# A change to a kernel

A Trainium2 kernel in Tile. Each change is traced through the code before it is run; then its result is given, and at the end why.

## The inputs

From the reference program:

~~~python
D_MODEL = 1024
BATCH = 1
SEQ = 1024
DEPTH = 1
HEAD_DIM = 64
CONV_CH = 256
CONV_WIDTH = 31
N_Q_HEADS = 12
N_KV_HEADS = 4
Q_PER_KV = N_Q_HEADS // N_KV_HEADS
NSA_WIDTH = N_Q_HEADS * HEAD_DIM
MIX_WIDTH = CONV_CH + NSA_WIDTH
KV_WIDTH = N_KV_HEADS * HEAD_DIM
CMP_LEN = 32
CMP_STRIDE = 16
CMP_HIDDEN = 256
SEL_BLOCK = 64
SEL_TOPK = 8
WINDOW = 512
Q_BLOCK = 64
N_BRANCH = 3
FORCED_BONUS = 1000.0
D_FF = -(-8 * D_MODEL // (3 * 256)) * 256
IN_COLS = 2 * CONV_CH + NSA_WIDTH + 6 * KV_WIDTH + N_BRANCH * N_Q_HEADS
EPS = 1e-6
kernel_name = "hymba_conformer_nsa_alibi_trunk"
_drawn_inputs = setup_inputs
def setup_inputs(seed: int = 0) -> dict:
    key = jax.random.key(seed)
    ks = jax.random.split(key, 20)
    f32 = jnp.float32
    def nrm(k, shape, scale):
        return jax.random.normal(k, shape, f32) * scale
    return {
        "x": nrm(ks[0], (BATCH, SEQ, D_MODEL), 1.0),
        "attn_norm": 1.0 + nrm(ks[1], (DEPTH, D_MODEL), 0.05),
        "w_in": nrm(ks[2], (DEPTH, D_MODEL, IN_COLS), D_MODEL ** -0.5),
        "conv_w": nrm(ks[3], (DEPTH, CONV_WIDTH, CONV_CH), CONV_WIDTH ** -0.5),
        "conv_b": nrm(ks[4], (DEPTH, CONV_CH), 0.01),
        "conv_ln_g": 1.0 + nrm(ks[5], (DEPTH, CONV_CH), 0.05),
        "conv_ln_b": nrm(ks[6], (DEPTH, CONV_CH), 0.01),
        "cmp_k_pe": nrm(ks[7], (DEPTH, CMP_LEN, HEAD_DIM), 0.1),
        "cmp_k_w1": nrm(ks[8], (DEPTH, CMP_LEN, HEAD_DIM, CMP_HIDDEN), (CMP_LEN * HEAD_DIM) ** -0.5),
        "cmp_k_w2": nrm(ks[9], (DEPTH, CMP_HIDDEN, HEAD_DIM), CMP_HIDDEN ** -0.5),
        "cmp_v_pe": nrm(ks[10], (DEPTH, CMP_LEN, HEAD_DIM), 0.1),
        "cmp_v_w1": nrm(ks[11], (DEPTH, CMP_LEN, HEAD_DIM, CMP_HIDDEN), (CMP_LEN * HEAD_DIM) ** -0.5),
        "cmp_v_w2": nrm(ks[12], (DEPTH, CMP_HIDDEN, HEAD_DIM), CMP_HIDDEN ** -0.5),
        "w_out": nrm(ks[13], (DEPTH, MIX_WIDTH, D_MODEL), MIX_WIDTH ** -0.5),
        "ffn_norm": 1.0 + nrm(ks[14], (DEPTH, D_MODEL), 0.05),
        "w_gate_up": nrm(ks[15], (DEPTH, D_MODEL, 2 * D_FF), D_MODEL ** -0.5),
        "w_down": nrm(ks[16], (DEPTH, D_FF, D_MODEL), D_FF ** -0.5),
        "final_norm": 1.0 + nrm(ks[17], (D_MODEL,), 0.05),
    }
def setup_inputs(seed=0):
    import zlib
    import numpy as np
    out = dict(_drawn_inputs(seed))
    spreads = {}
    factors = {'conv_b': 8.0,
     'conv_ln_g': 2.922,
     'conv_ln_b': 21.595,
     'cmp_k_pe': 38.743,
     'cmp_v_pe': 2.899}
    for name, (base, spread) in spreads.items():
        noise = np.random.default_rng([zlib.crc32(name.encode()), seed]).standard_normal(out[name].shape)
        drawn = base * np.exp(spread * noise) if base else spread * noise
        out[name] = jnp.asarray(drawn.astype(out[name].dtype))
    for name, factor in factors.items():
        out[name] = (out[name] * factor).astype(out[name].dtype)
    return out
~~~

## The kernel

This version passes the check below.

~~~python
import math
from contextlib import ExitStack
import numpy as np
import concourse.bass as bass
import concourse.tile as tile
from concourse import mybir
from concourse.masks import make_identity
from concourse._compat import with_exitstack
F32 = mybir.dt.float32
F32R = mybir.dt.float32r
AF = mybir.ActivationFunctionType
ALU = mybir.AluOpType
AX = mybir.AxisListType
PSUM = bass.MemoryType.PSUM
P = 128
T = 1024
DM = 1024
NT = T // P
KT = DM // P
CONV = 256
WIDTH = 31
HEADS = 12
GROUPS = 4
REP = HEADS // GROUPS
HD = 64
DFF = 2816
NF = DFF // P
EPS = 1e-6
SCALE = HD ** -0.5
BIG = 2.0 ** 96
BIG_C = 2.0 ** 104
CLAMP = 2.0 ** 90
FORCED = 1000.0
NEG = -1.0e30
C_Q = 2 * CONV
C_KC = C_Q + HEADS * HD
C_VC = C_KC + 256
C_KS = C_VC + 256
C_VS = C_KS + 256
C_KW = C_VS + 256
C_VW = C_KW + 256
C_G = C_VW + 256
WCH = 1096
def _slopes(n):
    def pow2(m):
        start = 2.0 ** (-8.0 / m)
        return [start ** (i + 1) for i in range(m)]
    c = 2 ** math.floor(math.log2(n))
    s = pow2(n) if c == n else pow2(c) + pow2(2 * c)[0::2][: n - c]
    return [float(v) for v in np.asarray(s, dtype=np.float32)]
SLOPES = _slopes(HEADS)
RATIO_B = 1.2
RATIO_C = 1.0
RATIO_D = 1.3
LEAD_D = -20.0
FIRST_B = 48
CMP_AT = (3, 6, 9, 12, 15, 18, 21, 24, 28, 32, 36, 40)
CMP_LAT = 3
CMP_PRE = 2
LEAD = 7.0
MIXLAT = 6.0
CMP_LAT2 = 2
@with_exitstack
def tile_hymba(ctx: ExitStack, tc, x, attn_norm, w_in, conv_w, conv_b, conv_ln_g, conv_ln_b,
               cmp_k_pe, cmp_k_w1, cmp_k_w2, cmp_v_pe, cmp_v_w1, cmp_v_w2,
               w_out, ffn_norm, w_gate_up, w_down, final_norm, out):
    nc = tc.nc
    dve, act, pool, pe, sp = nc.vector, nc.scalar, nc.gpsimd, nc.tensor, nc.sync
    def open_pool(name, side):
        stack = ExitStack()
        return stack, stack.enter_context(tc.tile_pool(name=name, bufs=1, side=side, reuse_waits="tile"))
    cp = ctx.enter_context(tc.tile_pool(name="const", bufs=1, side="left"))
    wp = ctx.enter_context(tc.tile_pool(name="weights", bufs=3, side="left"))
    ps = ctx.enter_context(tc.tile_pool(name="psum", bufs=4, space=PSUM))
    BANKS = {"s": 2, "t": 2, "o": 2, "z": 2}
    def bank(name, tag="z"):
        return ps.tile([P, 512], F32, tag=tag, name=name, bufs=BANKS[tag])
    q_d = tc.dram_tile([2, HEADS * HD, T], F32, name="q_d")
    ks_d = tc.dram_tile([2, 256, T], F32, name="ks_d")
    kw_d = tc.dram_tile([2, 256, T], F32, name="kw_d")
    vs_d = tc.dram_tile([T, GROUPS, P], F32, name="vs_d")
    vw_d = tc.dram_tile([T, GROUPS, P], F32, name="vw_d")
    mix_d = tc.dram_tile([2, DM, T], F32, name="mix_d")
    hot_d = tc.dram_tile([16, T], F32, name="hot_d")
    bias_d = tc.dram_tile([GROUPS, 16, 512], F32, name="bias_d")
    pc_d = tc.dram_tile([GROUPS, 4, P, 2 * REP * P], F32, name="pc_d")
    ident = cp.tile([P, P], F32, name="ident")
    make_identity(nc, ident)
    mhalf = cp.tile([P, 1], F32, name="mhalf")
    dve.memset(mhalf, -0.5)
    qsc = cp.tile([P, HEADS // 2], F32, name="qsc")
    for h in range(HEADS):
        pool.memset(qsc[(h % 2) * HD:(h % 2 + 1) * HD, h // 2:h // 2 + 1], -SCALE / SLOPES[h])
    gates = cp.tile([P, NT, 36], F32, name="gates")
    kc = cp.tile([P, GROUPS, 2, 64], F32R, name="kc")
    vcs = cp.tile([P, GROUPS, 2, HD], F32R, name="vcs")
    base = cp.tile([P, T + 640], F32, name="base")
    MM = 0.216
    def run(gen):
        for _ in gen:
            pass
    def weave(main, fill, ratio, lead=0.0):
        due = -lead
        for d in main:
            if d < 0:
                return
            due += d * ratio
            while due > 0:
                d2 = next(fill, None)
                if d2 is None:
                    break
                due -= d2
    class Feed:
        def __init__(self, loads, depth=3):
            self.loads, self.out, self.n, self.depth = loads, [], 0, depth
        def ahead(self, upto):
            while len(self.out) < min(upto, len(self.loads)):
                self.out.append(self.loads[len(self.out)]())
        def get(self, held=0):
            self.n += 1
            self.ahead(self.n - held + self.depth - 1)
            return self.out[self.n - 1]
    turn = [0, "z"]
    def acc_bank(name):
        turn[0] += 1
        return bank(name, turn[1][turn[0] % len(turn[1])])
    def load_w(parts, a, b, eng=pool):
        raw = wp.tile([P, WCH], F32, tag="raw", name="w_raw", bufs=2)
        hi = wp.tile([P, WCH], F32R, tag="whi", name="w_hi")
        lo = wp.tile([P, WCH], F32R, tag="wlo", name="w_lo")
        n = a * b
        v = raw[:, :n].rearrange("p (k c) -> p k c", k=a)
        for c, src in parts:
            sp.dma_start(v[:, :, c:c + src.shape[-1]], src.rearrange("(k p) c -> p k c", p=P))
        act.copy(hi[:, :n], raw[:, :n])
        eng.tensor_sub(lo[:, :n], raw[:, :n], hi[:, :n].bitcast(F32))
        return (hi[:, :n].rearrange("p (k c) -> p k c", k=a), lo[:, :n].rearrange("p (k c) -> p k c", k=a))
    def split(hi, lo, src):
        act.copy(hi, src)
        dve.tensor_sub(lo, src, hi.bitcast(F32))
    def norm_rows(dst, src, grow, p, tmp):
        ss = p.tile([P, 1], F32, tag="ss", name="ss", bufs=4)
        act.activation(tmp, src, AF.Square, accum_out=ss)
        rs = p.tile([P, 1], F32, tag="rs", name="rs", bufs=4)
        dve.tensor_scalar(rs, ss, 1.0 / DM, EPS, op0=ALU.mult, op1=ALU.add)
        pool.tensor_tensor(rs, rs, mhalf, op=ALU.pow)
        dve.scalar_tensor_tensor(dst, src, rs, grow, op0=ALU.mult, op1=ALU.mult)
    def transpose_tile(src, hhi, hlo, col, tag="t"):
        for jj in range(2):
            b = bank("tp", tag)
            for k in range(4):
                pe.transpose(b[:, k * P:(k + 1) * P], src[:, (jj * 4 + k) * P:(jj * 4 + k + 1) * P], ident)
            b3 = b.rearrange("p (k t) -> p k t", k=4)
            split(hhi[:, jj * 4:jj * 4 + 4, col:col + P], hlo[:, jj * 4:jj * 4 + 4, col:col + P], b3)
    pq_stack, pq = open_pool("pq", "right")
    p1_stack, p1 = open_pool("p1", "left")
    p2_stack, p2 = open_pool("p2", "left")
    pa_stack, pa = open_pool("pa", "right")
    def a4(name):
        return pa.tile([P, DM], F32, tag="a4", name=name, bufs=3)
    def t3(shape, dt, name, bufs=3):
        return pq.tile(shape, dt, tag=name, name=name, bufs=bufs)
    hhi = [p.tile([P, KT, 512], F32R, name=f"hhi{h}") for h, p in enumerate((pa, p1))]
    hlo = [p.tile([P, KT, 512], F32R, name=f"hlo{h}") for h, p in enumerate((pa, p1))]
    xts = []
    for t in range(NT):
        if t < 4:
            if t % 2 == 0:
                x2 = pa.tile([P, 2, DM], F32, tag="xc", name="xt", bufs=2)
            xts.append(x2[:, t % 2, :])
        elif t < 6:
            if t % 2 == 0:
                x2 = p2.tile([P, 2, DM], F32, tag="y", name="xt")
            xts.append(x2[:, t % 2, :])
        else:
            xts.append(p2.tile([P, DM], F32, tag="cacc", name="xt", bufs=2))
        sp.dma_start(xts[t], x[0, t * P:(t + 1) * P, :])
        if t == 0:
            grow = a4("grow")
            sp.dma_start(grow, attn_norm[0].partition_broadcast(P))
    for t in range(NT):
        xt = xts[t]
        xn = a4("xn")
        norm_rows(xn, xt, grow, pa, xn)
        transpose_tile(xn, hhi[t // 4], hlo[t // 4], (t % 4) * P)
    rows = a4("rows")[:, :P]
    dve.memset(rows, 0.0)
    sp.dma_start(rows[0:62, :], conv_w[0].rearrange("w (a c) -> (w a) c", a=2))
    sp.dma_start(rows[62:64, :], conv_b[0].rearrange("(a c) -> a c", a=2))
    sp.dma_start(rows[64:66, :], conv_ln_g[0].rearrange("(a c) -> a c", a=2))
    sp.dma_start(rows[66:68, :], conv_ln_b[0].rearrange("(a c) -> a c", a=2))
    sp.dma_start(rows[68:84, :], cmp_k_pe[0].rearrange("(j l) d -> j (l d)", l=2))
    sp.dma_start(rows[84:100, :], cmp_v_pe[0].rearrange("(j l) d -> j (l d)", l=2))
    rt = bank("rt", "t")
    pe.transpose(rt[:, :P], rows, ident)
    cols = p1.tile([P, P], F32, name="cols")
    dve.tensor_copy(cols, rt[:, :P])
    cb = pq.tile([P, NT, 64], F32, name="cb")
    pool.iota(cb, pattern=[[P, NT], [-16, 64]], base=0, channel_multiplier=1,
              allow_small_or_imprecise_dtypes=True)
    pool.tensor_scalar(cb, cb, -15.5, None, op0=ALU.add)
    pool.affine_select(cb, cb, pattern=[[P, NT], [-16, 64]], compare_op=ALU.is_ge, fill=BIG_C,
                       base=-31, channel_multiplier=1)
    ft = pq.tile([P, NT, 16], F32, name="ft")
    pool.memset(ft, FORCED)
    pool.affine_select(ft, ft, pattern=[[-P, NT], [64, 16]], compare_op=ALU.is_ge, fill=0.0,
                       base=127, channel_multiplier=-1)
    pool.memset(ft[:, :, 0:1], FORCED)
    pool.affine_select(ft, ft, pattern=[[P, NT], [-64, 16]], compare_op=ALU.is_ge, fill=NEG,
                       base=0, channel_multiplier=1)
    hot = a4("hot")
    pool.memset(hot[0:16, :], 1.0)
    pool.affine_select(hot[0:16, :], hot[0:16, :], pattern=[[1, T]], compare_op=ALU.is_ge, fill=0.0,
                       base=0, channel_multiplier=-64)
    pool.affine_select(hot[0:16, :], hot[0:16, :], pattern=[[-1, T]], compare_op=ALU.is_ge, fill=0.0,
                       base=63, channel_multiplier=64)
    sp.dma_start(hot_d, hot[0:16, :])
    pool.iota(base[:, :T], pattern=[[-1, T]], base=896, channel_multiplier=1,
              allow_small_or_imprecise_dtypes=True)
    pool.affine_select(base[:, :T], base[:, :T], pattern=[[-1, T]], compare_op=ALU.is_ge, fill=BIG,
                       base=896, channel_multiplier=1)
    pool.iota(base[:, T:T + P], pattern=[[-1, P]], base=512, channel_multiplier=1,
              allow_small_or_imprecise_dtypes=True)
    pool.affine_select(base[:, T:T + P], base[:, T:T + P], pattern=[[1, P]], compare_op=ALU.is_ge, fill=BIG,
                       base=-1, channel_multiplier=-1)
    pool.tensor_copy(base[:, T + P:], base[:, 512:T])
    def win_chunk(c0):
        return load_w([(0, w_in[0, :, c0:c0 + P])], KT, P)
    def gemm_t(o, wh, wl, hf):
        n = 0
        for k in range(KT):
            for a, b in ((wh, hhi), (wl, hhi), (wh, hlo)):
                pe.matmul(o, a[:, k, :], b[hf][:, k, :], start=n == 0, stop=n == 3 * KT - 1)
                n += 1
                yield MM
    def project_d(feed, dst, row, halves, scaled=False):
        wh, wl = feed.get()
        for hf in halves:
            o = acc_bank("zo")
            yield from gemm_t(o, wh, wl, hf)
            zh = p1.tile([P, 512], F32R, tag="zh", name="zh", bufs=2)
            zl = p1.tile([P, 512], F32R, tag="zl", name="zl", bufs=2)
            if scaled:
                sc = qsc[:, row // P:row // P + 1]
                act.mul(zh, o, sc)
                dve.scalar_tensor_tensor(zl, o, sc, zh.bitcast(F32), op0=ALU.mult, op1=ALU.subtract)
            else:
                split(zh, zl, o)
            for i, z in ((0, zh), (1, zl)):
                sp.dma_start(dst[i, row:row + P, hf * 512:(hf + 1) * 512], z.bitcast(F32))
    def compress_in(c0, pe_col):
        xh = pa.tile([P, 8, GROUPS, 68], F32R, tag="xc", name="xh", bufs=2)
        xl = pa.tile([P, 8, GROUPS, 68], F32R, tag="xc", name="xl", bufs=2)
        for X in (xh, xl):
            pool.memset(X[:, :, :, 64:68].bitcast(F32), 0.0)
        for s in range(2):
            split(xh[:, :, 0, 64 + s], xl[:, :, 0, 64 + s], cols[:, pe_col + 8 * s:pe_col + 8 * s + 8])
        ws = [win_chunk(c0 + m * P) for m in range(2)]
        for hf in range(2):
            for m in range(2):
                wh, wl = ws[m]
                o = acc_bank("zc")
                run(gemm_t(o, wh, wl, hf))
                for g2 in range(2):
                    for l2 in range(2):
                        src = o[g2 * 64:(g2 + 1) * 64, :].rearrange("p (c j l) -> p j c l", j=8, l=2)[:, :, :, l2]
                        sl = slice(l2 * 64, (l2 + 1) * 64)
                        dh = xh[sl, :, m * 2 + g2, hf * 32:hf * 32 + 32]
                        dl = xl[sl, :, m * 2 + g2, hf * 32:hf * 32 + 32]
                        split(dh, dl, src)
        return xh, xl
    def compress(xh, xl, w1, w2):
        w1f = w1[0].rearrange("l d h -> (l d) h")
        hs = [bank("h0"), bank("h1")]
        n = 0
        for jc in range(4):
            wh, wl = load_w([(0, w1f[jc * 512:(jc + 1) * 512, :])], 4, 256, dve)
            for j4 in range(4):
                j, s = (jc * 4 + j4) % 8, jc // 2
                for a, b in ((wh, xh), (wl, xh), (wh, xl)):
                    for ht in range(2):
                        pe.matmul(hs[ht][:, :264], a[:, j4, ht * P:(ht + 1) * P], b[:, j, :, s:s + 66],
                                  start=n < 2, stop=n >= 94)
                        n += 1
        ah = pa.tile([P, 2, 256], F32R, tag="ah", name="ah")
        al = pa.tile([P, 2, 256], F32R, tag="al", name="al")
        for ht in range(2):
            bc = pa.tile([P, 1], F32, tag="bc", name="bc", bufs=2)
            dve.tensor_copy(bc, hs[ht][:, 64:65])
            af = pa.tile([P, 256], F32, tag="af", name="af")
            act.activation(af.rearrange("p (g n) -> p g n", g=GROUPS),
                           hs[ht][:, :264].rearrange("p (g n) -> p g n", g=GROUPS)[:, :, 0:64],
                           AF.Silu, bias=bc)
            split(ah[:, ht, :], al[:, ht, :], af)
        w2r = pa.tile([P, 2, HD], F32, tag="w2r", name="w2r")
        sp.dma_start(w2r, w2[0].rearrange("(t p) d -> p t d", p=P))
        w2h = pa.tile([P, 2, P], F32R, tag="w2h", name="w2h")
        w2l = pa.tile([P, 2, P], F32R, tag="w2l", name="w2l")
        for c in range(2):
            split(w2h[:, :, c * HD:(c + 1) * HD], w2l[:, :, c * HD:(c + 1) * HD], w2r)
        return ah, al, w2h, w2l
    def compress_k(ah, al, w2h, w2l):
        o = bank("kc", "o")
        n = 0
        for ht in range(2):
            for a, b in ((w2h, ah), (w2l, ah), (w2h, al)):
                pe.matmul(o[:, :256], a[:, ht, :], b[:, ht, :], start=n == 0, stop=n == 5)
                n += 1
        split(kc[:, :, 0, :], kc[:, :, 1, :], o[:, :256].rearrange("p (g n) -> p g n", g=GROUPS))
    def compress_v(ah, al, w2h, w2l):
        o = bank("vc", "o")
        dup = pa.tile([P, 2, 2, GROUPS, 2, 64], F32R, tag="xc", name="dup", bufs=2)
        dh, dl = dup[:, 0], dup[:, 1]
        for c in range(2):
            for d, a in ((dh, ah), (dl, al)):
                dve.tensor_copy(d[:, :, :, c, :], a.bitcast(F32).rearrange("p t (g n) -> p t g n", g=GROUPS))
        for g in range(GROUPS):
            n = 0
            for ht in range(2):
                for a, b in ((dh, w2h), (dh, w2l), (dl, w2h)):
                    pe.matmul(o[:, g * HD:(g + 1) * HD], a[:, ht, g, :, :], b[:, ht, 0:HD],
                              start=n == 0, stop=n == 5)
                    n += 1
        o3 = o[:, :256].rearrange("p (g d) -> p g d", g=GROUPS)
        split(vcs[:, :, 0, :], vcs[:, :, 1, :], o3)
    def value_loads(c0, g0):
        return [lambda kh=kh: load_w([(0, w_in[0, kh * 512:(kh + 1) * 512, c0:c0 + 256]),
                                      (256, w_in[0, kh * 512:(kh + 1) * 512, C_G + g0:C_G + g0 + 18])], 4, 274)
                for kh in range(2)]
    def values(feed, g0, dst, hf):
        ws = [feed.get(), feed.get(1)]
        for t in range(hf * 4, hf * 4 + 4):
            o = acc_bank("vo")
            n = 0
            tt = slice((t % 4) * P, (t % 4 + 1) * P)
            for k in range(KT):
                wh, wl = ws[k // 4]
                for a, b in ((hhi, wh), (hhi, wl), (hlo, wh)):
                    pe.matmul(o[:, :274], a[hf][:, k, tt], b[:, k % 4, :], start=n == 0, stop=n == 3 * KT - 1)
                    n += 1
                    yield 0.117
            vv = p1.tile([P, GROUPS, 2, HD], F32R, tag="vv", name="vv", bufs=2)
            split(vv[:, :, 0, :], vv[:, :, 1, :], o[:, :256].rearrange("p (g d) -> p g d", g=GROUPS))
            gt = gates[:, t, g0:g0 + 18]
            act.activation(gt, o[:, 256:274], AF.Exp, scale=-1.0)
            dve.tensor_scalar(gt, gt, 1.0, None, op0=ALU.add)
            dve.reciprocal(gt, gt)
            sp.dma_start(dst[t * P:(t + 1) * P, :, :], vv.bitcast(F32).rearrange("p g s d -> p g (s d)"))
    def conv_in():
        y = p2.tile([P, 2, 30 + T], F32, tag="y", name="y")
        pool.memset(y[:, :, 0:30], 0.0)
        for ct in range(2):
            wvh, wvl = win_chunk(CONV + ct * P)
            wuh, wul = win_chunk(ct * P)
            for hf in range(2):
                ov, ou = acc_bank("cv"), acc_bank("cu")
                run(gemm_t(ov, wvh, wvl, hf))
                run(gemm_t(ou, wuh, wul, hf))
                sg = p1.tile([P, 512], F32, tag="zh", name="sg", bufs=2)
                act.activation(sg, ov, AF.Sigmoid)
                dve.tensor_mul(y[:, ct, 30 + hf * 512:30 + (hf + 1) * 512], ou, sg)
        return y
    def conv_tile(y, ct):
        ac = p2.tile([P, T], F32, tag="cacc", name="cacc", bufs=2)
        dve.tensor_scalar(ac, y[:, ct, 0:T], cols[:, ct:ct + 1], cols[:, 62 + ct:63 + ct], op0=ALU.mult, op1=ALU.add)
        for w in range(1, WIDTH):
            dve.scalar_tensor_tensor(ac, y[:, ct, w:w + T], cols[:, 2 * w + ct:2 * w + ct + 1], ac,
                                     op0=ALU.mult, op1=ALU.add)
        return ac
    def conv_norm(accs):
        for hf in range(2):
            ob = [bank("c0", "s"), bank("c1", "s")]
            for q4 in range(4):
                t = hf * 4 + q4
                b = bank("cl", "t")
                for ct in range(2):
                    pe.transpose(b[:, ct * P:(ct + 1) * P], accs[ct][:, t * P:(t + 1) * P], ident)
                st = p2.tile([P, 6], F32, tag="st", name="st", bufs=2)
                dve.bn_stats(st, b[:, :256])
                mv = p2.tile([P, 2], F32, tag="mv", name="mv", bufs=2)
                dve.bn_aggr(mv, st)
                rs = p2.tile([P, 1], F32, tag="crs", name="crs", bufs=4)
                dve.tensor_scalar(rs, mv[:, 1:2], EPS, None, op0=ALU.add)
                pool.tensor_tensor(rs, rs, mhalf, op=ALU.pow)
                cn = p2.tile([P, 256], F32, tag="cn", name="cn", bufs=2)
                dve.tensor_scalar(cn, b[:, :256], mv[:, 0:1], rs, op0=ALU.subtract, op1=ALU.mult)
                for ct in range(2):
                    pe.transpose(ob[ct][:, q4 * P:(q4 + 1) * P], cn[:, ct * P:(ct + 1) * P], ident)
            for ct in range(2):
                cf = p2.tile([P, 512], F32, tag="cf", name="cf")
                act.activation(cf, ob[ct], AF.Silu, scale=cols[:, 64 + ct:65 + ct], bias=cols[:, 66 + ct:67 + ct])
                zh = p1.tile([P, 512], F32R, tag="zh", name="mh", bufs=2)
                zl = p1.tile([P, 512], F32R, tag="zl", name="ml", bufs=2)
                split(zh, zl, cf)
                for i, z in ((0, zh), (1, zl)):
                    sp.dma_start(mix_d[i, ct * P:(ct + 1) * P, hf * 512:(hf + 1) * 512], z.bitcast(F32))
    def cmp_stage(g, qt):
        i0 = qt * 2
        qc = t3([P, REP, 256], F32R, "qc", 2)
        for w in range(2):
            sp.dma_start(qc[w * 64:(w + 1) * 64].bitcast(F32),
                         q_d[w, g * 192:(g + 1) * 192, i0 * P:(i0 + 2) * P].rearrange("(r d) t -> d r t", d=HD))
        s = t3([P, 6, 64], F32, "cs")
        s4 = s.rearrange("p (i r) n -> p i r n", r=REP)
        yield 0.0
        for il in range(2):
            sb = bank("sc", "s")
            for r in range(REP):
                pe.matmul(sb[:, r * P:(r + 1) * P], qc[:, r, il * P:(il + 1) * P], kc[:, g], start=True, stop=True)
            sb4 = sb[:, :384].rearrange("p (r c n) -> p r c n", r=REP, c=2)
            dve.tensor_tensor(s4[:, il], sb4[:, :, 0, :], cb[:, i0 + il, :].unsqueeze(1).to_broadcast([P, REP, 64]),
                              op=ALU.add)
            dve.tensor_tensor(s4[:, il], s4[:, il], sb4[:, :, 1, :], op=ALU.add)
        yield 0.7
        m = pq.tile([P, 6], F32, tag="cm", name="cm", bufs=3)
        dve.tensor_reduce(m, s, axis=AX.X, op=ALU.min)
        dve.tensor_scalar(m, m, CLAMP, None, op0=ALU.min)
        dve.tensor_tensor(s, s, m.unsqueeze(2).to_broadcast([P, 6, 64]), op=ALU.subtract)
        for r in range(REP):
            act.activation(s4[:, :, r, :], s4[:, :, r, :], AF.Exp, scale=-SLOPES[g * REP + r])
        l = pq.tile([P, 6], F32, tag="cl", name="cl", bufs=3)
        dve.tensor_reduce(l, s, axis=AX.X, op=ALU.add)
        dve.tensor_scalar(l, l, 1e-30, None, op0=ALU.max)
        dve.reciprocal(l, l)
        pool.tensor_tensor(s, s, l.unsqueeze(2).to_broadcast([P, 6, 64]), op=ALU.mult)
        pg = t3([P, 6, 64], F32, "pg")
        gt = gates[:, i0:i0 + 2, g * 9:(g + 1) * 9].rearrange("p i (r b) -> p i r b", b=3)[:, :, :, 0]
        pool.tensor_tensor(pg.rearrange("p (i r) n -> p i r n", r=REP), s4,
                           gt.unsqueeze(3).to_broadcast([P, 2, REP, 64]), op=ALU.mult)
        yield None
        pct = t3([P, 3, 2, P], F32R, "pct", 2)
        pt = bank("pt", "t")
        for v in range(3):
            pe.transpose(pt[:, v * P:(v + 1) * P], pg[:, 2 * v:2 * v + 2, :], ident)
        yield 0.33
        pt3 = pt[:, :384].rearrange("p (v q) -> p v q", q=P)
        for e in range(2):
            src = pt3[e * 64:(e + 1) * 64]
            act.copy(pct[0:64, :, e, :], src)
            dve.tensor_sub(pct[64:128, :, e, :], src, pct[0:64, :, e, :].bitcast(F32))
        sp.dma_start(pc_d[g, qt], pct.bitcast(F32).rearrange("p v e q -> p (v e q)"))
        done.add(("pc", g, qt))
        if qt < 2:
            return
        im = pq.tile([P, 2, 64], F32, tag="im", name="im", bufs=2)
        pool.tensor_tensor(im, s4[:, :, 0, :], s4[:, :, 1, :], op=ALU.add)
        pool.tensor_tensor(im, im, s4[:, :, 2, :], op=ALU.add)
        ib = pq.tile([P, 2, 16], F32, tag="ib", name="ib", bufs=2)
        im4 = im.rearrange("p i (j n) -> p i j n", n=4)
        dve.tensor_reduce(ib, im4, axis=AX.X, op=ALU.add)
        dve.tensor_tensor(ib[:, :, 1:16], ib[:, :, 1:16], im4[:, :, 0:15, 3], op=ALU.add)
        dve.tensor_tensor(ib, ib, ft[:, i0:i0 + 2, :], op=ALU.add)
        us = pq.tile([P, 2, 16], F32, tag="us", name="us", bufs=4)
        for il in range(2):
            mx = pq.tile([P, 8], F32, tag="mx", name="mx", bufs=2)
            dve.max(mx, ib[:, il, :])
            dve.match_replace(us[:, il, :], mx, ib[:, il, :], 4.0 * NEG)
        dve.tensor_tensor(us, us, ib, op=ALU.is_equal)
        chosen[g].append(us)
        if qt == 3:
            yield None
            ut = bank("ut", "t")
            for v in range(4):
                pe.transpose(ut[0:16, v * P:(v + 1) * P], chosen[g][v // 2][:, v % 2, :], ident)
            bt = pq.tile([16, 512], F32, tag="bt", name="bt")
            yield 0.43
            dve.tensor_scalar(bt, ut[0:16, :], BIG, None, op0=ALU.mult)
            sp.dma_start(bias_d[g], bt)
            done.add(("bias", g))
    chosen = [[] for _ in range(GROUPS)]
    done = set()
    def attention(p, bufs, extra, ratio):
        parts = ((0, 1), (2, 3), (4, 5, 6, 7))
        steps = [(part, g, i, br) for part in range(3) for g in range(GROUPS) for i in parts[part] for br in (1, 0)]
        kt, vt, q2s, pcts, prs, accs, both = {}, {}, {}, {}, {}, {}, {}
        def size(st):
            i = st[2]
            return i + 1 if st[3] == 0 else min(i + 1, 5)
        def load(st):
            part, g, i, br = st
            hf = i // 4
            ns = parts[part][-1] + 1
            if i == parts[part][0]:
                assert not hf or (("kv", g // 2) in done and ("v", g // 2) in done)
                src = (ks_d, kw_d)[br]
                kk = p.tile([P, 2, T], F32R, tag=f"k{br}", name="kt", bufs=bufs["k"])[:, :, :ns * P]
                kf = kk.bitcast(F32)
                sl = src[:, g * 64:(g + 1) * 64, :ns * P]
                sp.dma_start(kf[0:64, 0, :], sl[0])
                sp.dma_start(kf[64:128, 0, :], sl[0])
                sp.dma_start(kf[0:64, 1, :], sl[1])
                if br == 1:
                    sp.dma_start(kf[64:128, 1, :], sl[1])
                elif hf:
                    sp.dma_start(kf[64:80, 1, :], hot_d)
                kt[part, g, br] = kk
                vv = p.tile([P, NT, P], F32R, tag=f"v{br}", name="vt", bufs=bufs["v"])[:, :ns, :]
                sp.dma_start(vv.bitcast(F32), (vs_d, vw_d)[br][:ns * P, g, :].rearrange("(k p) d -> p k d", p=P))
                vt[part, g, br] = vv
            if br == 1:
                cols_i = slice(i * P, (i + 1) * P)
                q2 = p.tile([P, 2, REP, P], F32R, tag="q", name="q2", bufs=bufs["q"])
                qf = q2.bitcast(F32)
                qs = [q_d[w, g * 192:(g + 1) * 192, cols_i].rearrange("(r d) t -> d r t", d=HD) for w in range(2)]
                sp.dma_start(qf[0:64, 0], qs[0])
                sp.dma_start(qf[64:128, 0], qs[1])
                sp.dma_start(qf[0:64, 1], qs[0])
                if hf:
                    assert ("bias", g) in done
                    il = i - 4
                    for r in range(REP):
                        sp.dma_start(qf[64:80, 1, r, :], bias_d[g, :, il * P:(il + 1) * P])
                q2s[g, i] = q2
        def load_pct(st):
            part, g, i, br = st
            assert ("pc", g, i // 2) in done
            pct = p.tile([P, REP * P], F32R, tag="pct2", name="pct", bufs=2)
            sp.dma_start(pct.bitcast(F32), pc_d[g, i // 2, :, (i % 2) * REP * P:(i % 2 + 1) * REP * P])
            pcts[g, i] = pct
        def scores(st, r):
            part, g, i, br = st
            hf = i // 4
            kb = 80 if hf else 64
            if r == 0:
                load(st)
            nk = size(st)
            k0 = i + 1 - nk
            n = nk * P
            cut = {5: 384, 7: 384}.get(nk, 512)
            edges = [0, n] if n <= 512 else [0, cut, n]
            t0 = T - n if (br == 0 or nk < 5) else T
            if r == 0:
                prs[st] = [p.tile([P, REP], F32, tag="l3", name="l3", bufs=10)]
            l3 = prs[st][0]
            q2, kk_ = q2s[g, i], kt[part, g, br]
            if hf:
                pr = p.tile([P, T], F32, tag="pr", name="pr", bufs=bufs["pr"])
            else:
                if br == 1:
                    both[g, i, r] = p.tile([P, T], F32, tag="pr", name="pr", bufs=bufs["pr"])
                pr = both[g, i, r][:, (1 - br) * 512:(2 - br) * 512]
            m = 3.0e38
            dur = 0.0
            for a, e in zip(edges, edges[1:]):
                s = bank("s", "s")
                sv = s[:, :e - a]
                kk = slice(k0 * P + a, k0 * P + e)
                pe.matmul(sv, q2[:, 0, r, :], kk_[:, 0, kk], start=True, stop=False)
                if br == 0:
                    pe.matmul(sv, q2[0:kb, 1, r, :], kk_[0:kb, 1, kk], start=False, stop=True)
                else:
                    pe.matmul(sv, q2[:, 0, r, :], kk_[:, 1, kk], start=False, stop=True)
                dur += 2 * max(0.107, (e - a) / 2400.0)
                mn = p.tile([P, 1], F32, tag="m", name="m", bufs=16)
                dve.tensor_tensor_reduce(pr[:, a:e], sv, base[:, t0 + a:t0 + e], SLOPES[g * REP + r], m,
                                         ALU.add, ALU.min, mn)
                m = mn
            act.activation(pr[:, :n], pr[:, :n], AF.Exp, bias=m, scale=-1.0, accum_out=l3[:, r:r + 1])
            prs[st].append(pr)
            if r == REP - 1:
                cf = p.tile([P, REP], F32, tag="cf", name="cf", bufs=10)
                dve.tensor_scalar(l3, l3, 1e-30, None, op0=ALU.max)
                gv = gates[:, i, g * 9:(g + 1) * 9].rearrange("p (r b) -> p r b", b=3)[:, :, 1 + br]
                dve.reciprocal(l3, l3)
                dve.tensor_tensor(cf, gv, l3, op=ALU.mult)
                for r2 in range(REP):
                    x_ = prs[st][1 + r2][:, :n]
                    pool.tensor_tensor(x_, x_, cf[:, r2:r2 + 1].to_broadcast([P, n]), op=ALU.mult)
            return dur
        def transposed(st, kk):
            pt = bank("pt", "t")
            for r in range(REP):
                pe.transpose(pt[:, r * P:(r + 1) * P], prs[st][1 + r][:, kk * P:(kk + 1) * P], ident)
            ph = p.tile([P, REP * P], F32R, tag="ph", name="ph", bufs=bufs["ph"])
            pl = p.tile([P, REP * P], F32R, tag="pl", name="pl", bufs=bufs["ph"])
            split(ph, pl, pt[:, :384])
            return ph, pl
        def product(st, kk, ph, pl):
            part, g, i, br = st
            nk = size(st)
            dur = 0.32
            if br == 1 and kk == 0:
                accs[g, i] = bank("o", "o")
                pe.matmul(accs[g, i][:, :384], vcs[:, g], pcts[g, i], start=True, stop=False)
                dur += 0.16
            o = accs[g, i]
            v = vt[part, g, br][:, i + 1 - nk + kk, :]
            last = br == 0 and kk == nk - 1
            pe.matmul(o[:, :384], v, ph, start=False, stop=False)
            pe.matmul(o[:, :384], v, pl, start=False, stop=last)
            if last:
                ou = p.tile([P, 384], F32, tag="ou", name="ou")
                act.copy(ou[64:128, :], o[64:128, :384])
                dve.tensor_tensor(ou[0:64, :], o[0:64, :384], ou[64:128, :], op=ALU.add)
                oh = p.tile([P, 384], F32R, tag="oh", name="oh")
                act.copy(oh[0:64, :], ou[0:64, :])
                pool.tensor_sub(oh[64:128, :], ou[0:64, :], oh[0:64, :].bitcast(F32))
                r0 = CONV + g * 192
                done.add(("mix", g, i))
                for w in range(2):
                    sp.dma_start(mix_d[w, r0:r0 + 192, i * P:(i + 1) * P].rearrange("(r d) t -> d r t", d=HD),
                                 oh[w * 64:(w + 1) * 64, :].bitcast(F32).rearrange("d (r t) -> d r t", r=REP))
            return dur
        LAG = 2
        room = bufs["pr"] // REP
        def fits(n, want):
            used = sum(1 if st[2] >= 4 else 0.5 for st in steps[max(n, 0):want + 1])
            return math.ceil(used) <= room
        cost = [size(st) * 0.97 * (1 + ratio[st[0]]) for st in steps]
        asked = 0
        pend = []
        for n in range(-1, len(steps)):
            want, ahead = n + 2, 0.0
            while want < len(steps) and fits(n, want) and ahead < LEAD:
                ahead += cost[want - 1]
                want += 1
            want = min(want, len(steps))
            todo = [(st, r) for st in steps[asked:want] for r in range(REP)]
            asked = max(asked, want)
            if n < 0:
                load_pct(steps[0])
            elif steps[n][3] and n + 2 < len(steps):
                load_pct(steps[n + 2])
            ts = range(size(steps[n])) if n >= 0 else []
            m = max(len(ts), 1)
            total, given = len(todo), 0
            for k in range(m):
                if n >= 0:
                    ph, pl = transposed(steps[n], k)
                    yield 0.33
                    pend.append((steps[n], k, ph, pl))
                    if len(pend) > LAG:
                        yield product(*pend.pop(0))
                while given * m < total * (k + 1):
                    yield scores(*todo[given])
                    given += 1
            for fn in extra.get(n, ()):
                d = fn()
                if d:
                    yield d
        for a in pend:
            yield product(*a)
    xk = compress_in(C_KC, 68)
    y = conv_in()
    accs = [conv_tile(y, 0), conv_tile(y, 1)]
    compress_k(*compress(*xk, cmp_k_w1, cmp_k_w2))
    def q_load(m):
        return lambda: win_chunk(C_Q + m * P)
    def kv_loads():
        return [lambda c=c, m=m: win_chunk(c + m * P) for m in range(2) for c in (C_KW, C_KS)]
    def kv_project(feed, hf):
        for m in range(2):
            for dst in (kw_d, ks_d):
                yield from project_d(feed, dst, m * P, (hf,))
    feed = Feed([q_load(m) for m in range(6)])
    for m in range(6):
        run(project_d(feed, q_d, m * P, (0,), True))
    xv = compress_in(C_VC, 84)
    feed = Feed(value_loads(C_VS, 0) + value_loads(C_VW, 18))
    run(values(feed, 0, vs_d, 0))
    run(values(feed, 18, vw_d, 0))
    conv_norm(accs)
    for g in range(GROUPS):
        run(cmp_stage(g, 0))
    compress_v(*compress(*xv, cmp_v_w1, cmp_v_w2))
    run(kv_project(Feed(kv_loads()), 0))
    p2_stack.close()
    pa_stack.close()
    pc_stack, pc = open_pool("pc", "right")
    turn[1] = "z"
    def fill_b():
        f1 = Feed([q_load(0), q_load(1)] + value_loads(C_VS, 0) + [q_load(2)] + kv_loads()[:2] + value_loads(C_VW, 18)
                  + [q_load(m) for m in (3, 4, 5)] + kv_loads()[2:])
        for m in (0, 1):
            yield from project_d(f1, q_d, m * P, (1,), True)
        yield from values(f1, 0, vs_d, 1)
        done.add(("q", 0))
        yield from project_d(f1, q_d, 2 * P, (1,), True)
        done.add(("q", 1))
        for dst in (kw_d, ks_d):
            yield from project_d(f1, dst, 0, (1,))
        done.add(("kv", 0))
        yield from values(f1, 18, vw_d, 1)
        done.update({("v", 0), ("v", 1)})
        for m in (3, 4):
            yield from project_d(f1, q_d, m * P, (1,), True)
        done.add(("q", 2))
        yield from project_d(f1, q_d, 5 * P, (1,), True)
        done.add(("q", 3))
        for dst in (kw_d, ks_d):
            yield from project_d(f1, dst, P, (1,))
        done.add(("kv", 1))
    def ask(k, s):
        def go():
            while k and k not in done:
                next(fill)
            return next(s, None)
        return go
    def go_on(s):
        return lambda: next(s, None)
    def rest(s):
        def go():
            next(s, None)
            return sum(s, 0.0)
        return go
    stages = [(g, 1) for g in range(GROUPS)] + [(g, qt) for g in range(GROUPS) for qt in (2, 3)]
    extra = {}
    for (g, qt), at in zip(stages, CMP_AT):
        s = cmp_stage(g, qt)
        for dt, fn in ((-CMP_PRE, ask(("q", g) if qt > 1 else None, s)), (0, go_on(s)), (CMP_LAT, go_on(s)),
                       (CMP_LAT, go_on(s)), (CMP_LAT + CMP_LAT2, rest(s))):
            extra.setdefault(at + dt, []).append(fn)
    SETS = ((0, 1), (2, 3, 4, 5, 6, 7))
    x1s, h2, pools = {}, {}, {}
    def out_loads():
        return [lambda kq=kq, ch=ch, c=c: load_w(
            [(0, w_out[0, (kq * 4 + 2 * c) * P:(kq * 4 + 2 * c + 2) * P, ch * 512:(ch + 1) * 512])], 2, 512)
            for kq in range(2) for ch in range(2) for c in range(2)]
    def out_loads_k(p):
        def load(kt, ch):
            raw = p.tile([P, 512], F32, tag="oraw", name="o_raw")
            hi = p.tile([P, 512], F32R, tag="ohi", name="o_hi", bufs=2)
            lo = p.tile([P, 512], F32R, tag="olo", name="o_lo", bufs=2)
            sp.dma_start(raw, w_out[0, kt * P:(kt + 1) * P, ch * 512:(ch + 1) * 512])
            act.copy(hi, raw)
            pool.tensor_sub(lo, raw, hi.bitcast(F32))
            return hi, lo
        return [lambda kt=kq * 4 + k, ch=ch: load(kt, ch) for kq in range(2) for ch in range(2) for k in range(4)]
    def ffn_loads(fp):
        return ([lambda c=c: load_w([(0, w_gate_up[0, :, c:c + P])], KT, P)
                 for f in (2 * fp, 2 * fp + 1) for c in (f * P, DFF + f * P)]
                + [lambda f=f: load_w([(0, w_down[0, f * P:(f + 1) * P, :])], 1, DM) for f in (2 * fp, 2 * fp + 1)])
    def set_in(si, p):
        pools[si] = p
        nt = len(SETS[si])
        x1s[si] = [p.tile([P, DM], F32, name=f"x1_{t}") for t in SETS[si]]
        h2[si] = [p.tile([P, KT, nt * P], F32R, name=f"h2_{si}_{w}") for w in range(2)]
        for t, x1 in zip(SETS[si], x1s[si]):
            sp.dma_start(x1, x[0, t * P:(t + 1) * P, :])
    def mix_in(si, kq):
        assert all(("mix", g, i) in done for g in range(GROUPS) for i in SETS[si])
        t0, n = SETS[si][0] * P, len(SETS[si]) * P
        mix = [pools[si].tile([P, 4, n], F32R, tag="act", name="mix", bufs=2) for _ in range(2)]
        for w in range(2):
            sp.dma_start(mix[w].bitcast(F32),
                         mix_d[w, kq * 512:(kq + 1) * 512, t0:t0 + n].rearrange("(k p) t -> p k t", p=P))
        return mix
    def out_proj(feed, si, tags):
        for kq in range(2):
            mix = mix_in(si, kq)
            yield MIXLAT
            for ch in range(2):
                ws = [feed.get(), feed.get(1)]
                for t, x1 in enumerate(x1s[si]):
                    o = bank("wo", tags[t % len(tags)])
                    n = 0
                    for k in range(4):
                        wh, wl = ws[k // 2]
                        for a, b in ((0, wh), (0, wl), (1, wh)):
                            pe.matmul(o, mix[a][:, k, t * P:(t + 1) * P], b[:, k % 2, :], start=n == 0, stop=n == 11)
                            n += 1
                            yield MM
                    xs = x1[:, ch * 512:(ch + 1) * 512]
                    dve.tensor_tensor(xs, o, xs, op=ALU.add)
    def out_proj_k(feed, si, tags):
        for kq in range(2):
            mix = mix_in(si, kq)
            feed.ahead(feed.n + 2)
            yield 0.0 if kq == 0 else MIXLAT
            for ch in range(2):
                os = [bank("wo", tags[t % len(tags)]) for t in range(len(x1s[si]))]
                for k in range(4):
                    wh, wl = feed.get()
                    for t, o in enumerate(os):
                        for n, (a, b) in enumerate(((0, wh), (0, wl), (1, wh))):
                            pe.matmul(o, mix[a][:, k, t * P:(t + 1) * P], b, start=k == 0 and n == 0,
                                      stop=k == 3 and n == 2)
                            yield MM
                for o, x1 in zip(os, x1s[si]):
                    xs = x1[:, ch * 512:(ch + 1) * 512]
                    dve.tensor_tensor(xs, o, xs, op=ALU.add)
    def load_row(vec, p):
        g = p.tile([P, DM], F32, tag="grow", name="grow")
        sp.dma_start(g, vec.partition_broadcast(P))
        return g
    def ffn_norm_in(si, tag):
        p = pools[si]
        grow = load_row(ffn_norm[0], p)
        for t, x1 in enumerate(x1s[si]):
            xn = p.tile([P, DM], F32, tag="a4", name="xn")
            norm_rows(xn, x1, grow, p, xn)
            yield 4.0
            transpose_tile(xn, h2[si][0], h2[si][1], t * P, tag)
            yield 0.9
    def norm_out(si, ts, grow, p):
        for t in ts:
            xn = pools[si].tile([P, DM], F32, tag="a4", name="xo")
            norm_rows(xn, x1s[si][t], grow, p, xn)
            tt = SETS[si][t]
            sp.dma_start(out[0, tt * P:(tt + 1) * P, :], xn)
    def ffn(feed, fp, si, tags, after=None):
        p = pools[si]
        nt = len(SETS[si])
        n_all = nt * P
        aw = p.tile([P, 2, 2, n_all], F32R, tag="act", name="aw", bufs=2)
        nb = 0
        chunks = [(c, min(c + 512, n_all)) for c in range(0, n_all, 512)]
        for f2 in range(2):
            gu = [[], []]
            if n_all == 256:
                o2 = bank("gu", tags[nb % len(tags)])
                nb += 1
                gu = [[o2[:, 0:256]], [o2[:, 256:512]]]
            for s in range(2):
                wh, wl = feed.get()
                if n_all > 256:
                    for c in chunks:
                        gu[s].append(bank("gu", tags[nb % len(tags)])[:, :c[1] - c[0]])
                        nb += 1
                for (a, e), o in zip(chunks, gu[s]):
                    n = 0
                    for k in range(KT):
                        for w, h in ((wh, 0), (wl, 0), (wh, 1)):
                            pe.matmul(o, w[:, k, :], h2[si][h][:, k, a:e], start=n == 0, stop=n == 3 * KT - 1)
                            n += 1
                            yield (e - a) / 2380.0
            for (a, e), g_, u_ in zip(chunks, gu[0], gu[1]):
                af = p.tile([P, min(512, n_all)], F32, tag="af", name="af", bufs=2)[:, :e - a]
                act.activation(af, g_, AF.Silu)
                dve.tensor_tensor(af, u_, af, op=ALU.mult)
                split(aw[:, 0, f2, a:e], aw[:, 1, f2, a:e], af)
        yield 3.0
        wd = [feed.get(), feed.get(1)]
        for t in range(nt):
            for ch in range(2):
                o = bank("dn", tags[nb % len(tags)])
                nb += 1
                n = 0
                for k in range(2):
                    wh, wl = wd[k]
                    for a, b in ((0, wh), (0, wl), (1, wh)):
                        pe.matmul(o, aw[:, a, k, t * P:(t + 1) * P], b[:, 0, ch * 512:(ch + 1) * 512],
                                  start=n == 0, stop=n == 5)
                        n += 1
                        yield MM
                xs = x1s[si][t][:, ch * 512:(ch + 1) * 512]
                dve.tensor_tensor(xs, o, xs, op=ALU.add)
            if after:
                after(t)
    def ffn_all():
        return [ld for fp in range(NF // 2) for ld in ffn_loads(fp)]
    p3 = {}
    def fill_all():
        yield from fill_b()
        p1_stack.close()
        p3["stack"], p = open_pool("p3", "left")
        feed = Feed(out_loads() + ffn_all())
        set_in(0, p)
        yield MIXLAT
        yield from out_proj(feed, 0, "z")
        yield from ffn_norm_in(0, "z")
        for fp in range(NF // 2):
            yield from ffn(feed, fp, 0, "z")
        grow = load_row(final_norm, p)
        norm_out(0, range(len(SETS[0])), grow, p)
    def second(feed, p):
        set_in(1, p)
        yield from out_proj_k(Feed(out_loads_k(p), 2), 1, "sotsot")
        yield from ffn_norm_in(1, "t")
    BUFS = dict(k=1, v=1, q=3, pr=9, ph=3)
    fill = fill_all()
    with tc.manual_schedule(engines={mybir.EngineType.PE}):
        for _ in range(FIRST_B):
            next(fill)
        weave(attention(pc, BUFS, extra, (RATIO_B, RATIO_B, RATIO_C)), fill, RATIO_C)
        pc_stack.close()
        pq_stack.close()
        pd_stack, pd = open_pool("pd", "right")
        weave(second(None, pd), fill, RATIO_D, LEAD_D)
        run(fill)
    feed = Feed(ffn_all())
    tags = "zsotzsot"
    for fp in range(NF // 2 - 1):
        run(ffn(feed, fp, 1, tags))
    grow = load_row(final_norm, pd)
    run(ffn(feed, NF // 2 - 1, 1, tags, lambda t: norm_out(1, (t,), grow, pd)))
    pd_stack.close()
    p3["stack"].close()
_INS = ['x', 'attn_norm', 'w_in', 'conv_w', 'conv_b', 'conv_ln_g', 'conv_ln_b',
        'cmp_k_pe', 'cmp_k_w1', 'cmp_k_w2', 'cmp_v_pe', 'cmp_v_w1', 'cmp_v_w2',
        'w_out', 'ffn_norm', 'w_gate_up', 'w_down', 'final_norm']
_OUTS = [((1, 1024, 1024), 'float32')]
def kernel(**inputs):
    import numpy as _np
    import concourse.bacc as _bacc
    import concourse.tile as _tile
    from concourse import mybir as _mybir
    from concourse.bass_utils import run_bass_kernel_spmd as _run
    nc = _bacc.Bacc("TRN2", target_bir_lowering=False, num_devices=1)
    arrays, args = {}, []
    for name in _INS:
        a = _np.ascontiguousarray(inputs[name])
        arrays[f"in_{name}_dram"] = a
        args.append(nc.dram_tensor(f"in_{name}_dram", a.shape, _mybir.dt.from_np(a.dtype), kind="ExternalInput").ap())
    for i, (shape, dtype) in enumerate(_OUTS):
        dt = _mybir.dt.from_np(_np.dtype(dtype))
        args.append(nc.dram_tensor(f"out_{i}_dram", shape, dt, kind="ExternalOutput").ap())
    with _tile.TileContext(nc, schedule_with_timeline_sim=True) as tc:
        tile_hymba(tc, *args)
    r = _run(nc, [arrays], core_ids=[0])
    got = tuple(r.results[0][f"out_{i}_dram"] for i in range(len(_OUTS)))
    return got[0]
~~~

## The check

Each version is built for the chip and then run in the instruction-level simulator with its race detector on. The run must end, and the outputs must be finite and agree with the reference within bounds. A version can fail by a data race, a semaphore race, a deadlock, NaN or inf, wrong values, a read of memory that it has not written, or a refusal by the build. The simulator fills memory that was never written with NaN and refuses most reads of bytes that still belong to an earlier tile. Tile gives a tile its slot at its first write; tiles of one tag take their slots in the order in which the code first writes them, while other ready work may be reordered; a deadlock over slots is found when the kernel is built.

## Change 1, to the kernel above

~~~diff
--- before.py
+++ after.py
@@ -72,7 +72,7 @@
     cp = ctx.enter_context(tc.tile_pool(name="const", bufs=1, side="left"))
     wp = ctx.enter_context(tc.tile_pool(name="weights", bufs=3, side="left"))
     ps = ctx.enter_context(tc.tile_pool(name="psum", bufs=4, space=PSUM))
-    BANKS = {"s": 2, "t": 2, "o": 2, "z": 2}
+    BANKS = {"s": 3, "t": 2, "o": 1, "z": 2}
     def bank(name, tag="z"):
         return ps.tile([P, 512], F32, tag=tag, name=name, bufs=BANKS[tag])
     q_d = tc.dram_tile([2, HEADS * HD, T], F32, name="q_d")
~~~

### Trace

1. The diff has one hunk. `BANKS` goes from `{"s": 2, "t": 2, "o": 2, "z": 2}` to `{"s": 3, "t": 2, "o": 1, "z": 2}`. It touches the slot counts of PSUM tags `s` and `o`, through `bank()`, in every user of them. Shapes, indices and semaphores written by hand are untouched.

2. Space. Each `[P, 512]` F32 tile is 2 KiB per partition, which is one bank. 3 + 2 + 1 + 2 = 8 tiles. The Trainium skill's PSUM page gives 8 banks of 2 KiB per partition, so the pool fits exactly.

3. Tag `s`, now 3. Its users are `bank("c0", "s")` and `bank("c1", "s")`, two live at once, then `bank("sc", "s")` and `bank("s", "s")`, one per piece of a score row. One more slot only lengthens the rotation. Each tile still gets its own `start=True` or transposes before it is read, so nothing relies on having exactly two slots.

4. Tag `o` before attention. `compress_k` takes `bank("kc", "o")`, ends its group at `stop=n == 5`, and evacuates with `split`. `compress_v` takes `bank("vc", "o")`, runs four groups in disjoint columns one after another, and evacuates. Each holds one tile. One slot suffices; the second waits for the first's `split`, which needs no later use of `o`.

5. Tag `o` in attention. Can two accumulators be open together? `steps` lists `for g ... for i ... for br in (1, 0)`, so (g, i) runs its window branch and then its selected branch before the next i. `pend` is popped from the front, so products keep that order.
   - First trip, (part 0, g 0, i 0): `br == 1 and kk == 0` opens `accs[0, 0]`; `last` at br 0, kk 0 closes it. The evacuation is `act.copy(ou[64:128, :], o[64:128, :384])` and the DVE add that follows.
   - Then i = 1 opens its tile, waiting on those two reads. A middle trip, part 2, g 1, i 5, has size 5 for br 1 and 6 for br 0: eleven products, one tile.
   
   The copy and the add read the finished bank and `ou`; neither waits on a later PE instruction that needs `o`. There is a stall at each i but no cycle.

6. Tag `o` in `out_proj_k`. `second` calls it with `si` 1 and tags `"sotsot"`. `SETS[1] = (2, 3, 4, 5, 6, 7)`, so `x1s[1]` has six tiles. The line `os = [bank("wo", tags[t % len(tags)]) for t in range(len(x1s[si]))]` gives s, o, t, s, o, t: two tiles each of `s`, `t` and `o`. The slots are now 3, 2 and 1. Are all six live at once?
   - At kq 0, ch 0, k 0, the loop `for t, o in enumerate(os)` writes t 0 to s, t 1 to o, t 2 to t, t 3 to s, then at t 4 makes the first write of the second `o` tile.
   - The only `o` slot belongs to t 1's tile. Its group ends at `stop=k == 3 and n == 2`, and its reader is `dve.tensor_tensor(xs, o, xs, op=ALU.add)` after the whole k loop.
   - So t 4's first matmul at k 0 waits for t 1's DVE add, which waits for t 1's matmuls at k 3.

7. Could the PE run t 1's k 1 to k 3 matmuls first? The call sits inside `with tc.manual_schedule(engines={mybir.EngineType.PE})`, whose builder code is not shown; read by its name, PE issues in the written order, in which t 1's k 1 comes after t 4's k 0.
   Even a free order does not escape. `ohi` and `olo` have `bufs=2`, so k 2's weights take the slots of k 0's, and those are still to be read by t 4's and t 5's k 0 matmuls. t 4 at k 0 needs t 1's k 3, which needs k 2's and k 3's weights, which need t 4 at k 0. The cycle is closed either way.

8. Remaining users. `ffn` in set 1 with `"zsotzsot"` opens four `gu` banks per f2: z, s, o, t, then again z, s, o, t. One `o` is open at a time, and its reader, the multiply, needs only finished groups. `dn` tiles are evacuated singly. `out_proj` and the other fill work of set 0 use only `z`. No second fault appears.

9. Weighing: the wait cycle in `out_proj_k` is certain on every schedule and involves slots, so it should be found while the kernel is built, before any value exists. The stalls in attention cost only time. The forecast is a deadlock over the single `o` slot.

Verdict before the run: it deadlocks (chance of passing: 2 in 100).

### Result

The version deadlocked.

~~~text
DeadlockException: Deadlock detected!
Tile mix_11607 (needed by I-11609, InstDMACopy from kernel.py::745) is waiting for a slot of tag 'act' of pool 'pd' (bufs=2); all of that tag's slots are held by mix_11009, mix_11010.
Tile grow_15486 (needed by I-15487, InstDMACopy from kernel.py::784) is waiting for a slot of tag 'grow' (without tag= or offset=, a tile's tag is its name) of pool 'pd' (bufs=1); all of that tag's slots are held by grow_11821.
Tile o_raw_11395 (needed by I-11398, InstDMACopy from kernel.py::724) is waiting for a slot of tag 'oraw' of pool 'pd' (bufs=1); all of that tag's slots are held by o_raw_11315.
Tile o_hi_11316 (needed by I-11319, InstTensorCopy from kernel.py::725) is waiting for a slot of tag 'ohi' of pool 'pd' (bufs=2); all of that tag's slots are held by o_hi_11014, o_hi_11020.
Tile wo_11230 (needed by I-11282, InstMatmult from kernel.py::776) is waiting for a slot of tag 'o' of pool 'psum' (bufs=1); all of that tag's slots are held by wo_11227.
Tile w_hi_11306 (needed by I-11309, InstTensorCopy from kernel.py::135) is waiting for a slot of tag 'whi' of pool 'weights' (bufs=3); all of that tag's slots are held by w_hi_11211, w_hi_11217, w_hi_11261.
Tile w_raw_11951 (needed by I-11954, InstDMACopy from kernel.py::134) is waiting for a slot of tag 'raw' of pool 'weights' (bufs=2); all of that tag's slots are held by w_raw_11305, w_raw_11351.
If the tiles on a line above must be live at the same time, raise bufs= for their tag or give some of them another tag.
  line 908, in kernel: with _tile.TileContext(nc, schedule_with_timeline_sim=True) as tc:
~~~

## Trying a fix

Steps 6 and 7 found this. `wo_11230`, needed by matmul I-11282, is the second `o` tile; `wo_11227` holds the slot of tag `o` (`bufs=1`). `o_hi_11014` and `o_hi_11020` hold the two `ohi` slots that step 7 counts with `bufs=2`. `"sotsot"` must follow slots 3, 1, 2.

~~~diff
--- before.py
+++ after.py
@@ -866,5 +866,5 @@
     def second(feed, p):
         set_in(1, p)
-        yield from out_proj_k(Feed(out_loads_k(p), 2), 1, "sotsot")
+        yield from out_proj_k(Feed(out_loads_k(p), 2), 1, "sotsts")
         yield from ffn_norm_in(1, "t")
     BUFS = dict(k=1, v=1, q=3, pr=9, ph=3)
~~~

The six accumulators become three of `s`, one of `o` and two of `t`, exactly the slots of `BANKS`. The next six wait only for finished groups and their DVE adds. The woven fill uses `z`, and `ffn_norm_in` takes `t` after the last add. The single `o` slot in attention was already passed in the build, since the message shows `wo_11227`, a tile of `out_proj_k`, holding that slot. A later fault in `ffn` stays possible but unlikely. Chance of passing: 93 in 100.

The patched version passed the check.

The run confirms that the tag string was the fault, with `"s": 3` and `"o": 1` both kept; it was not run on a chip. The two held `ohi` tiles in the message belong to k 0 and k 1, and step 7 names only k 0's of these; the waiting `o_hi_11316` is k 2's. The patch cures the fault: each tag now has as many slots as accumulators open at once, and the arithmetic is unchanged. It gives up nothing of the change. Another place to mend was the loop nest, with `k` inside the row tiles as in `out_proj`, at the price of holding more weight tiles.

## Why change 1 failed

The deciding rule comes from the code and the message: tiles of one tag that are live together may not outnumber that tag's `bufs`. In `out_proj_k` the loop over `k` is outside the loop over row tiles, so every bank of `os` stays open until its add. The kernel before the change ran the same loop, protected by two `o` slots.

On a chip. The build stops while the instructions are being ordered, so no program exists and nothing reaches a chip.

The trace in hindsight. The forecast was right, and by the real cause. Step 6 decided it. Step 7 read PE order off the name `manual_schedule`, a guess, but its second argument, through `bufs=2` of `ohi`, stands without it. Step 3 is false in "Its users are": it lists only `c0`, `c1`, `sc` and the score pieces, while `out_proj_k` also takes two `s` banks, three in the patched version, and `ffn` of set 1 takes `s` for `gu` and `dn`. The result settles step 9's expectation that the build finds the cycle, and the patched version's pass bears out steps 5 and 8, that one `o` slot is enough for attention and for `ffn`.

To carry over. When slots are taken from a tag, find every set of tiles that must be open at once, such as banks held across an outer accumulation loop, count its tiles per tag, and compare each count with that tag's new `bufs`.
